# A change to a kernel

A Trainium2 kernel in raw Bass. Each change is traced through the code before it is run; then its result is given, and at the end why.

## The inputs

From the reference program:

~~~python
D_MODEL = 1024
BATCH = 1
SEQ = 512
DEPTH = 2
DEC_BATCH = 8
DEC_SEQ = 8
PAST_LEN = 2048
PAGE_SIZE = 128
N_A_LAYERS = DEPTH // 2
N_B_LAYERS = DEPTH - N_A_LAYERS
GROUP_SIZE = 16
N_GROUPS = D_MODEL // GROUP_SIZE
STATE_DIM = 64
HEAD_DIM = 64
N_Q_HEADS = D_MODEL // HEAD_DIM
N_KV_HEADS = max(1, N_Q_HEADS // 8)
Q_PER_KV = N_Q_HEADS // N_KV_HEADS
WINDOW = 128
WIN_BUF = min(WINDOW, PAST_LEN)
ATTN_SCALE = 1.0 / math.sqrt(HEAD_DIM)
PEER_HEADS = 8
N_KEYS = 128
N_EXPERTS = N_KEYS * N_KEYS
PEER_TOPK = 16
PEER_DKEY = 256
PEER_DHALF = PEER_DKEY // 2
PEER_BLOCK = 128
EPS = 1e-5
kernel_name = 'yoco_s5_swa_sink_peer_step'
~~~

The reference program's inputs, by name, type and shape:

~~~text
x_prompt: float32 [1, 512, 1024]
x_sample: float32 [8, 8, 1024]
state_ssm_re: float32 [1, 8, 64, 64]
state_ssm_im: float32 [1, 8, 64, 64]
cache_k_win: float32 [8, 128, 2, 64]
cache_v_win: float32 [8, 128, 2, 64]
norm_mix: float32 [2, 1024]
norm_ffn: float32 [2, 1024]
norm_kv: float32 [1024]
norm_final: float32 [1024]
ssm_lam_re: float32 [1, 64, 64]
ssm_lam_im: float32 [1, 64, 64]
ssm_log_dt: float32 [1, 64]
ssm_b_re: float32 [1, 64, 64, 16]
ssm_b_im: float32 [1, 64, 64, 16]
ssm_c_re: float32 [1, 64, 16, 64]
ssm_c_im: float32 [1, 64, 16, 64]
ssm_d: float32 [1, 1024]
ssm_w_glu: float32 [1, 1024, 2048]
w_kv: float32 [1024, 256]
w_q: float32 [1, 1024, 1024]
attn_sinks: float32 [1, 16]
w_o: float32 [1, 1024, 1024]
peer_w_q: float32 [2, 1024, 2048]
peer_sub_keys: float32 [2, 8, 2, 128, 128]
peer_u: float32 [2, 16384, 1024]
peer_v: float32 [2, 16384, 1024]
~~~

## The kernel

This version passes the check below. Parts that the changes do not touch are left out, as marked.

~~~python
from contextlib import ExitStack
import concourse.bass as bass
from concourse import mybir
ALU = mybir.AluOpType
ACT = mybir.ActivationFunctionType
AX = mybir.AxisListType
F32 = mybir.dt.float32
BF16 = mybir.dt.bfloat16
I32 = mybir.dt.int32
U32 = mybir.dt.uint32
P = 128
D = 1024
KT = D // P
SEQ, NSEQ, STEPS = 512, 8, 8
TOK = SEQ + NSEQ * STEPS
FULL = SEQ // P
TILES = FULL + 1
LAST = TOK - SEQ
Q = 8
CH = SEQ // Q
NC = CH + NSEQ
G, GS, SD = 64, 16, 64
PAIRS = G // 2
BLK = Q * GS
HEADS, NKEY, TOPK = 8, 128, 16
QH, KVH, HD = 16, 2, 64
QPK = QH // KVH
WIDE = P + LAST
SCALE = HD ** -0.5
EPS = 1e-5
NEG = -1.0e30
LOWEST = -3.0e38
PI = 3.141592653589793
class Chain:
    def __init__(self, eng, sem):
        self.eng, self.sem, self.n = eng, sem, 0
    def __call__(self, ins):
        ins.then_inc(self.sem, 1)
        self.n += 1
        self.eng.wait_ge(self.sem, self.n)
    def reset(self):
        self.eng.sem_clear(self.sem)
        self.n = 0
class Steps:
    def __init__(self, eng, sem):
        self.eng, self.sem, self.n = eng, sem, 0
    def __call__(self, ins):
        ins.then_inc(self.sem, 1)
        self.n += 1
    def settle(self):
        self.eng.wait_ge(self.sem, self.n)
# ... lines 52 to 61 stand in the diff
        self.packed = tile == FULL
        first = 16 * layer + 8 * group + 2 * pair
        self.heads = (first, first + 1) if self.packed else (first + i,)
        self.dve_rows = LAST_ROWS if number == SLOTS - 1 else DVE_ROWS if number in SHARED and not self.packed else ()
        self.rows = [k for k in range(TOPK) if k not in self.dve_rows]
        self.first = self.packed or i == 0
        self.last = self.packed or i == 1
def all_slots():
    out = []
    for layer in range(2):
        for group in range(2):
            for pair in range(HEADS // 2):
                last = layer and pair == HEADS // 2 - 1
                for tile in ((2, FULL, 3) if last else (2, 3, FULL)) if group else (0, 1):
                    out += [Slot(len(out) + i, layer, group, pair, tile, i) for i in range(1 if tile == FULL else 2)]
    return out
SLOT = all_slots()
PE_DONE = [sum(len(s.rows) for s in SLOT[:j]) for j in range(SLOTS + 1)]
DVE_DONE = [TOPK * j - PE_DONE[j] for j in range(SLOTS + 1)]
BLOCKS = [sum(s.last for s in SLOT[:j]) for j in range(SLOTS + 1)]
FIRST_USE = {q: min(j for j in range(SLOTS) if q in SLOT[j].heads) for q in range(32)}
LAST_USE = {q: max(j for j in range(SLOTS) if q in SLOT[j].heads) for q in range(32)}
TURNED_IN = {FIRST_USE[q] - 3: q for q in range(2, 32)}
COPIED_IN = {FIRST_USE[q] - 2: q for q in range(2, 32)}
LATE_IN = {51: 3, 52: FULL}
QUERY_AT = (0, 2, 4, 6, 10, 12, 14, 15)
GLU_AT = [(j, k) for j in range(2, 10) for k in range(TOPK) if j not in TURNED_IN or k not in QUERY_AT]
GLU_STEP = {at: n for n, at in enumerate(GLU_AT)}
GATE_IN = {(3, 1): 0, (4, 1): 1, (5, 1): 2, (7, 1): 3, (8, 1): 4, (9, 1): 5}
MIX_IN = {(3, 10): 0, (4, 10): 1, (6, 2): 2, (7, 10): 3, (8, 10): 4, (10, 1): 5}
NORM_IN = {10: 2, 11: 3, 12: 4, 30: 5, 31: 6, 48: 7, 50: 8, 51: 9}
FINAL_IN = {54: 0, 56: 1, 70: 2, 71: FULL}
FINALS = (0, 1, 2, FULL, 3)
def turned_before(q, half):
    return 2 * q + half + (6 if q > 25 else 4)
def turned_by(j):
    late = {0: 2, 1: 4, 54: 57, 55: 57, 56: 58}
# ... lines 99 to 104 stand in the diff
    return j > 0 and not (SLOT[j].first and k < 2)
class Plan:
    def __init__(self):
        self.tensor, self.scalar, self.vector, self.bank = {}, {}, {}, {}
        self.at = 0
    def put(self, table, at, step):
        table.setdefault(divmod(at, TOPK), []).append(step)
        return at
    def room(self, at):
        j, k = divmod(at, TOPK)
        if j in TURNED_IN and j not in (49, 50):
# ... lines 116 to 122 stand in the diff
        for i in range(pieces):
            while len(self.tensor.get(divmod(self.at, TOPK), ())) >= self.room(self.at):
                self.at += 1
            self.put(self.tensor, self.at, name + (i,))
        return self.at
    def by_scalar(self, name, pieces, earliest=0):
        return self.put(self.scalar, self.task(name, pieces, earliest) + 3, name)
    def by_vector(self, name, pieces, earliest=0):
        return self.put(self.vector, self.task(name, pieces, earliest) + 2, name)
def turn_rows(plan, name, n, earliest):
    for half in range(2):
# ... lines 134 to 140 stand in the diff
    plan.put(plan.vector, at + 5, ("refine", tile))
    plan.put(plan.scalar, at + 7, ("shrink", tile))
    return at + 9
def softmax_steps(plan, name, tile, steps, peak, free):
    start = max(peak + 2, free)
    for n, i in enumerate(steps):
        plan.put(plan.scalar, start + n, (name + "exp", tile, i))
    total = plan.put(plan.vector, start + len(steps) + 1, (name + "sum", tile, steps[0] // 4))
    return start + len(steps), {i: plan.put(plan.scalar, total + 2 + n, (name + "scale", tile, i))
                                for n, i in enumerate(steps)}
def attend(plan, group):
    first = 2 * group
    tiles = (first, first + 1)
    ready = {}
    if group == 0:
        for k in range(KT):
            plan.put(plan.scalar, TOPK * 12 + 4 + 7 * k, ("wqa", 0, k))
            plan.put(plan.scalar, TOPK * 15 + 9 + k // 2, ("wkv", k))
        plan.put(plan.vector, TOPK * 13 + 15, ("pad",))
        x0 = turn_rows(plan, "ax", 0, norm_steps(plan, 0, 16))
        kv = plan.by_scalar(("kv", 0), 4, x0 + 2)
        kt = plan.by_scalar(("kt", 0), 1, kv + 2)
        x1 = turn_rows(plan, "ax", 1, norm_steps(plan, 1, 17))
        kv = plan.by_scalar(("kv", 1), 4, x1 + 2)
        last = 1
    else:
        for k in range(KT):
            plan.put(plan.scalar, TOPK * 32 + 4 + 7 * k, ("wqa", 1, k))
        x2 = turn_rows(plan, "ax", 2, norm_steps(plan, 2, 34))
        kv = plan.by_scalar(("kv", 2), 4, x2 + 2)
        kt = plan.by_scalar(("kt", 2), 1, kv + 2)
        x3 = turn_rows(plan, "ax", 3, norm_steps(plan, 3, 36))
        kv = plan.by_scalar(("kv", 3), 4, x3 + 2)
        x4 = turn_rows(plan, "ax", 4, norm_steps(plan, 4, 37))
        plan.by_scalar(("kt", 3), 1, kv + 2)
        kv = plan.by_scalar(("kv", 4), 4, x4 + 2)
        plan.put(plan.vector, x4 + 8, ("clear",))
        last = 4
    for i in range(QPK):
        turned = plan.by_scalar(("q", group, i), 4)
        if i == 0:
            plan.by_scalar(("kt", last), 1, kv + 2)
        for t in tiles if i else ():
            ready[t, i - 1] = plan.by_vector(("s", t, i - 1), 1)
    for t in tiles:
        ready[t, QPK - 1] = plan.by_vector(("s", t, QPK - 1), 1, turned + 2)
    free, peak, scaled = 0, 0, {}
    for g in range(2):
        for t in tiles:
            for a in range(2):
                peak = plan.put(plan.vector, max(peak, ready[t, 4 * g + 3]) + 1, ("max", t, g, a))
            peak = plan.put(plan.vector, peak + 1, ("peak", t, g))
            free, done = softmax_steps(plan, "", t, range(4 * g, 4 * g + 4), peak, free)
            scaled.update({(t, i): at for i, at in done.items()})
    for g in range(2):
        for t in tiles:
            for i in range(4 * g, 4 * g + 4):
                plan.by_scalar(("pt", t, i), 1, scaled[t, i] + 2)
        if group and g == 0:
            pairs = plan.put(plan.scalar, turned + 2, ("pairs",))
            for half in range(2):
                bank = plan.by_scalar(("kb", half), 1)
# ... lines 203 to 205 left out
            _, scores = softmax_steps(plan, "s", FULL, range(4), peak + 2, free + 2)
# ... lines 207 to 219 left out
def whole_plan():
    plan = Plan()
    for slot in (10, 11, 12):
        turn_rows(plan, "xt", NORM_IN[slot], TOPK * slot + 9)
    added = output_steps(plan, *attend(plan, 0))
    assert added[0] < TOPK * 30 + 2 and added[1] < TOPK * 31 + 2, added
    for slot in (30, 31):
        turn_rows(plan, "xt", NORM_IN[slot], TOPK * slot + 9)
# ... lines 228 to 240 left out
def build(nc, io):
    with ExitStack() as ctx:
# ... lines 243 to 303 left out
        QT = area(24064, QPK, 2 * P + LAST)
        KZ = area(26624, KVH, SEQ)
# ... lines 306 to 310 left out
        SB = area(9216, NSEQ, WIDE)
# ... lines 312 to 354 left out
        ps = ctx.enter_context(nc.psum_tensor("ps", [P, 8, 512], F32))
# ... lines 356 to 463 left out
        def _(sp):
# ... lines 465 to 518 left out
            for n, row in enumerate((4, 1)):
                sp.dma_start(GCOL[:, n, :], io["gains"][row, :].rearrange("(k p) -> p k", p=P),
# ... lines 521 to 570 left out
        def _(dve):
# ... lines 572 to 760 left out
            def halves(j, step):
                for i in range(2):
# ... lines 763 to 777 left out
                    else:
                        if i == 0:
                            route.settle()
                        last = dve.max_index(at[:, 8:16], v[:, 8:16], sc2)
                if step == 4:
                    last.then_inc(halved, 1)
# ... lines 784 to 822 left out
            def dot(j, k):
# ... lines 824 to 828 left out
                else:
                    x = x_rows(SLOT[j].tile)
# ... lines 831 to 839 left out
            def add_row(j, k):
                g, done = TOPK * j + k, DVE_DONE[j] + SLOT[j].dve_rows.index(k)
                t = SLOT[j].tile
                dve.wait_ge(weights, j + 1)
                if done:
                    dve.wait_ge(rows_added, done)
                if BLOCKS[j]:
                    dve.wait_ge(flushed, BLOCKS[j])
                dve.wait_ge(v_in[g % RING], 16 * (g // RING + 1))
                dve.scalar_tensor_tensor(H[:, t, :], VROWS[:, g % RING, :], av[:, j % 2, k:k + 1], H[:, t, :],
                                         ALU.mult, ALU.add).then_inc(rows_added, 1)
            def flush(j):
                t = SLOT[j].tile
                dve.wait_ge(products, PE_DONE[j + 1])
                dve.wait_ge(rows_added, DVE_DONE[j + 1])
                dve.tensor_tensor(H[:, t, :], H[:, t, :], ps[:, 0:2, :].rearrange("p a b -> p (a b)"), ALU.add)\
                   .then_inc(flushed, 1)
            def final_square(t, n):
                dve.wait_ge(flushed, BLOCKS[max(j for j in range(SLOTS) if SLOT[j].tile == t) + 1])
# ... lines 859 to 885 left out
                                         MASK.rearrange("p (h n) -> p h n", n=P)[:, h[0]:2, :].unsqueeze(1)
                                         .to_broadcast([P, KVH, len(h), P]), ALU.mult, ALU.add).then_inc(emptied_by(task), 1)
            def row_max(t, g, a):
                for i in range(4 * g, 4 * g + 4):
                    await_emptied(dve, ("s", t, i))
                x = PROBS[:, t % 2, a, halves_of(t)[0]:2, 4 * g:4 * g + 4, :].rearrange("p h i n -> p i h n")
                c(dve.tensor_reduce(mx[:, t % 2, 0, 8 * g + a:8 * g + 8:2], x, AX.XY, ALU.max))
            def peak(m, sink, done):
                c(dve.tensor_tensor(m[:, 0, :], m[:, 0, :], sink, ALU.max))
                c(dve.tensor_tensor(m[:, 1, :], sink, m[:, 0, :], ALU.subtract))
                dve.tensor_scalar(m[:, 0, :], m[:, 0, :], -1.0, None, ALU.mult).then_inc(done, 1)
            def inverse(m, done):
                c(dve.tensor_tensor(m[:, 2, :], m[:, 2, :], m[:, 3, :], ALU.add))
                dve.reciprocal(m[:, 2, :], m[:, 2, :]).then_inc(done, 1)
            def add_output(t, b):
                task = "wo", t, b
                rows = H[0:tokens(t), t, b * 512:(b + 1) * 512]
                await_filled(dve, task)
                dve.tensor_tensor(rows, rows, ps[0:tokens(t), bank_of(task), :], ALU.add).then_inc(emptied_by(task), 1)
            def sample_mask(r):
                task = "ss", r
                await_filled(dve, task)
                dve.wait_ge(smask_in, 16)
                dve.scalar_tensor_tensor(SB[:, 2 * r:2 * r + 2, :],
                                         ps[:, bank_of(task), 0:2 * WIDE].rearrange("p (a b) -> p a b", a=2), SCALE,
                                         SMASK[:, 2 * r:2 * r + 2, :], ALU.mult, ALU.add).then_inc(emptied_by(task), 1)
            def sample_peak():
                for r in range(4):
                    await_emptied(dve, ("ss", r))
                c(dve.tensor_reduce(mx[:, 2, 0, 0:NSEQ], SB, AX.X, ALU.max))
                peak(mx[:, 2, :, 0:NSEQ], sinks[:, QH:QH + 1].to_broadcast([P, NSEQ]), s_peaks)
            def attend(name, *at):
                if name == "s":
                    mask_scores(*at)
                elif name == "wo":
                    add_output(*at)
                elif name == "mean":
                    attention_mean(*at)
                elif name == "refine":
                    attention_refine(*at)
                elif name == "pad":
                    dve.memset(KZ, 0.0).then_inc(padded, 1)
                elif name == "max":
                    row_max(*at)
                elif name == "peak":
                    t, g = at
                    peak(mx[:, t % 2, :, 8 * g:8 * g + 8], sinks[:, 8 * g:8 * g + 8], peaks)
                elif name == "sum":
                    t, g = at
                    dve.wait_ge(exps_of, quarter(t, g) + 1)
                    inverse(mx[:, t % 2, :, 8 * g:8 * g + 8], inverses)
                elif name == "clear":
                    for half in range(2):
                        await_filled(dve, ("ax", FULL, half))
                    dve.memset(QBD, 0.0).then_inc(cleared, 1)
                elif name == "ss":
                    sample_mask(*at)
                elif name == "smax":
                    sample_peak()
                else:
                    dve.wait_ge(s_exps, 1)
                    inverse(mx[:, 2, :, 0:NSEQ], s_inverses)
# ... lines 948 to 955 stand in the diff
                    if j < SLOTS - 1 and k < 5:
                        merge(j + 1, k)
                    if j < SLOTS - 1 and 5 <= k < 10:
                        name_experts(j + 1, k - 5)
                    if 1 < j < SLOTS - 2 and 10 <= k < 15:
# ... lines 961 to 968 stand in the diff
                    attend(*step)
                if j in NORM_IN:
                    n = NORM_IN[j]
                    if k == 2:
                        if n % TILES == FULL:
                            dve.wait_ge(twice, 16 * (n // TILES + 1))
                        if n < TILES:
                            dve.wait_ge(mixed, 2 * n)
                        else:
                            await_both(dve, "wo", n % TILES)
                        mean_square(n)
                    if k == 5:
                        refine(n)
                    if k == 6:
                        if n >= TILES:
                            dve.wait_ge(router_gain_in, 32)
                        normalise(n)
                if j in FINAL_IN:
                    if k == 5:
                        dve.wait_ge(gainf_in, 16)
                        final_square(FINAL_IN[j], tokens(FINAL_IN[j]))
                    if k == 9:
                        final_scale(FINAL_IN[j], tokens(FINAL_IN[j]))
                if j == 0:
                    first_slot(k)
            def first_slot(k):
                if k == 7:
                    mix_whole(1)
                if k == 8:
                    mean_square(1)
                if k == 9:
                    refine(1)
                    normalise(1)
            def second_slot(k):
                if k < 5:
                    halves(2, k)
                elif k < 10:
                    merge(2, k - 5)
                elif k < 13:
                    name_experts(2, k - 10)
                elif k == 13:
                    name_experts(2, 3)
                    name_experts(2, 4)
                elif k == 14:
                    halves(3, 0)
                    halves(3, 1)
                    halves(3, 2)
                else:
                    halves(3, 3)
                    halves(3, 4)
            def slots():
                for j in range(SLOTS):
                    for k in range(TOPK):
                        dot(j, k)
                        between(j, k)
                weigh(SLOTS - 1)
                for k in SLOT[-1].dve_rows:
                    add_row(SLOTS - 1, k)
                flush(SLOTS - 1)
            def route_first(j):
                for step in range(5):
                    halves(j, step)
# ... lines 1031 to 1051 left out
        def _(act):
# ... lines 1053 to 1138 left out
            def to_psum(j):
                s = SLOT[j]
# ... lines 1141 to 1163 left out
            def diagonal(j, k):
                s = SLOT[j]
                if k not in s.rows:
                    return
                i = s.rows.index(k)
                g = PE_DONE[j] + i
                if i == 0:
                    act.wait_ge(weights, j + 1)
                if g > 3:
                    act.wait_ge(products, g - 3)
                act.activation(DIAG[:, g % 4, :], (fold if s.packed else ident)[:, :], ACT.Copy,
                               scale=av[:, j % 2, k:k + 1]).then_inc(diags, 1)
# ... lines 1176 to 1199 left out
            def copy_keys(t):
# ... lines 1201 to 1206 left out
                for a in range(KVH):
                    rows = slice(a * HD, a * HD + HD)
                    last = act.copy(KZ[rows, a, t * P:(t + 1) * P], ps[rows, bank_of(task), 0:P])
                last.then_inc(emptied_by(task), 1)
# ... lines 1211 to 1222 left out
            def copy_weighed(t, r):
                task = "pv", t, r
                await_filled(act, task)
                for a in range(KVH):
                    rows = slice(a * HD, a * HD + HD)
                    last = act.copy(QT[rows, 2 * r:2 * r + 2, columns(t)],
                                    ps[rows, bank_of(task), a * 2 * P:(a + 1) * 2 * P].rearrange("p (i n) -> p i n", i=2))
                last.then_inc(emptied_by(task), 1)
# ... lines 1231 to 1249 left out
            def copy_weighed_sample(half):
                task = "sv", half
                await_filled(act, task)
                for a in range(KVH):
                    rows = slice(a * HD, a * HD + HD)
                    out = QT[rows, :, 2 * P:2 * P + LAST].rearrange("p i (b s) -> p i b s", s=STEPS)
                    last = act.copy(out[:, :, 4 * half:4 * half + 4],
                                    ps[rows, bank_of(task), :].rearrange("p (b a i s) -> p a i b s", b=4, a=2, s=STEPS)[:, a])
                last.then_inc(emptied_by(task), 1)
            def square(t):
                act.wait_ge(flushed, BLOCKS[max(j for j in range(PER_LAYER) if SLOT[j].tile == t) + 1])
# ... lines 1261 to 1275 left out
            def exponentials(t, i):
# ... lines 1277 to 1281 left out
                for a in range(KVH):
                    at = slice(2 * i + a, 2 * i + a + 1)
                    x = PROBS[:, t % 2, a, h[0]:2, i, :]
                    last = act.activation(x, x, ACT.Exp, bias=m[:, 0, at], accum_out=m[:, 2, at])
                if i % 4 == 3:
                    last.then_inc(exps_of, 1)
            def scale_probs(t, i):
                m, h = mx[:, t % 2], halves_of(t)
                act.wait_ge(inverses, quarter(t, i // 4) + 1)
                for a in range(KVH):
                    x = PROBS[:, t % 2, a, h[0]:2, i, :]
                    last = act.activation(x, x, ACT.Copy, scale=m[:, 2, 2 * i + a:2 * i + a + 1])
                last.then_inc(probs, 1)
            def sample_exponentials(r):
# ... lines 1296 to 1299 left out
                for b in (2 * r, 2 * r + 1):
                    last = act.activation(SB[:, b, :], SB[:, b, :], ACT.Exp, bias=m[:, 0, b:b + 1], accum_out=m[:, 2, b:b + 1])
                if r == 3:
                    last.then_inc(s_exps, 1)
# ... lines 1304 to 1321 left out
                    copy_buffered_keys(*at)
                elif name == "pairs":
                    pair_queries()
                elif name == "sp":
                    copy_sample_probs(*at)
                elif name == "sv":
                    copy_weighed_sample(*at)
                elif name == "square":
                    square(*at)
                elif name == "root":
                    attention_root(*at)
                elif name == "shrink":
                    shrink(*at)
                elif name == "wkv":
                    scale_kv_weights(*at)
                elif name == "wqa":
                    scale_query_weights(*at)
                elif name == "exp":
                    exponentials(*at)
                elif name == "scale":
                    scale_probs(*at)
                elif name == "sexp":
                    sample_exponentials(at[1])
                else:
                    scale_sample_probs(at[1])
            def beside(j, k):
                if k == 9 and j in TURNED_IN:
                    q = TURNED_IN[j]
                    turned_copy_of(q, 0, query_columns(q), turned_before(q, 1))
                if k == 2 and j in COPIED_IN:
                    q = COPIED_IN[j]
                    turned_copy_of(q, 1, query_columns(q), turned_before(q, 2))
                if k == 2 and j - 1 in LATE_IN:
                    late_copies(LATE_IN[j - 1])
                if k == 3 and j == 1:
                    sc_copy(2)
                if k == 6 and 0 < j < SLOTS - 2:
                    sc_copy(j + 2)
                if k == 8 and j < SLOTS - 1:
                    softmax(j + 1)
                if (j, k) in GATE_IN:
                    sigmoid_half(GATE_IN[j, k])
                if k == 3 and j in NORM_IN:
                    root(NORM_IN[j])
                if k == 7 and j in FINAL_IN:
                    final_root(FINAL_IN[j], tokens(FINAL_IN[j]))
                if k == 10 and j == 0:
                    root(1)
                    xt_copy(1)
                    for q, half in ((0, 0), (0, 1), (1, 0)):
                        turned_copy_of(q, half, columns(1), 2 * q + half + 5)
                if k == 0 and j == 1:
                    turned_copy_of(1, 1, columns(1), 8)
                for step in PLAN.scalar.get((j, k), ()):
                    attend(*step)
            def final_root(t, n):
                act.wait_ge(last_ms, FINALS.index(t) + 1)
                act.activation(rt[0:n, t, 1:2], rt[0:n, t, 0:1], ACT.Sqrt).then_inc(last_root, 1)
            def slots():
                for j in range(SLOTS):
                    if j > 1 and SLOT[j].first:
                        to_psum(j)
# ... lines 1384 to 1395 stand in the diff
            act.wait_ge(states_out, 32)
            for q in range(2):
                for half in range(2):
                    turned_copy_of(q, half, columns(0), 2 * q + half + 1)
                sc_copy(q)
            softmax(0)
            sigmoid_whole(1)
            to_psum(1)
            act.wait_ge(fold_in, 16)
            slots()
            final_root(3, P)
        @block.tensor
        def _(pe):
            pe.wait_ge(ident_in, 16)
            pe.wait_ge(normed, Q)
            for r, groups in enumerate(UR):
                if r >= 4:
                    pe.wait_ge(turned_out, r - 3)
                for i, g in enumerate(groups):
                    mm = pe.transpose(ps[:, r % 4, i * NC:(i + 1) * NC], XN[0:NC, g, :, :].rearrange("p s j -> p (s j)"), ident[0:NC, 0:NC])
                mm.then_inc(turned, 1)
            pe.wait_ge(ends_copied, 2)
            for r, (ri, q0) in enumerate(WR):
                n = NU + r
                pe.wait_ge(e_ready, ri + 1)
                pe.wait_ge(turned_out, n - 3)
                for i in range(4):
                    mm = pe.transpose(ps[:, n % 4, i * P:(i + 1) * P], E[:, ri, q0 + i, :], ident[:, :])
                mm.then_inc(turned, 1)
            pe.wait_ge(turned_out, NU + NW)
            for r, pairs in enumerate(VR):
                if r >= 4:
                    pe.wait_ge(v_act, 4 * (r - 3))
                half = len(pairs) // 2
                for i, q in enumerate(pairs):
                    for g2 in range(2):
                        b, j = 2 * (r % 4) + i // half, 2 * (i % half) + g2
                        mm = pe.matmul(ps[:, b, j * NC:(j + 1) * NC],
                                       WIN[:, q, g2, :, :].rearrange("p r n -> p (r n)"), U[:, 2 * q + g2, :],
                                       start=True, stop=True)
                mm.then_inc(v_ready, 1)
            pe.wait_ge(c_paired, 4)
            pe.wait_ge(v_act, 4 * len(VR))
            for b in range(2):
                for q in range(16 * b, 16 * b + 16):
                    out = ps[:, 4 + b, q % 16 * 2 * GS:(q % 16 + 1) * 2 * GS]
                    for ri in range(2):
                        pe.matmul(out, E[:, ri, q, :], CPAIR[:, ri, q, :], start=(ri == 0 and q % 16 == 0), stop=False,
                                  skip_group_check=True)
                if b == 0:
                    pe.wait_ge(skip_made, 1)
                pe.matmul(ps[:, 4 + b, :], ident[0:GS, :], SKIP[:, 32 * b:32 * b + 32, :].rearrange("p g j -> p (g j)"),
                          start=False, stop=True, skip_group_check=True).then_inc(k_ready, 1)
            pe.wait_ge(k_in, 16 * (Q - 1))
            pe.wait_ge(k_copied, 2)
            def within_chunks(r):
                for i in range(8):
                    out = ps[0:NC, 2 + 2 * (r % 3) + i % 2, (i // 2) * BLK:(i // 2 + 1) * BLK]
                    mm = pe.matmul(out, U[:, 8 * r + i, :], K[:, :, 8 * r + i, :], start=(i < 2), stop=(r >= 3 and i > 5),
                                   skip_group_check=True)
                return mm
            def turn_z(kt):
# ... lines 1458 to 1523 left out
            def late_queries(tile, k):
# ... lines 1525 to 1529 left out
                for m in (2 * k, 2 * k + 1):
                    part, kt = divmod(m, KT)
# ... lines 1532 to 1535 left out
            def scores(j):
                s = SLOT[j]
# ... lines 1538 to 1547 left out
            def add_product(j, k):
                s = SLOT[j]
                if k not in s.rows:
                    return
                i, g = s.rows.index(k), TOPK * j + k
                if s.first and i == 0 and BLOCKS[j]:
                    pe.wait_ge(flushed, BLOCKS[j])
                pe.wait_ge(diags, PE_DONE[j] + i + 1)
                pe.wait_ge(v_in[g % RING], 16 * (g // RING + 1))
                for half in range(2):
                    mm = pe.matmul(ps[:, half, :], DIAG[:, (PE_DONE[j] + i) % 4, :],
                                   VROWS[:, g % RING, half * 512:(half + 1) * 512],
                                   start=(s.first and i == 0), stop=False, skip_group_check=True)
                mm.then_inc(products, 1)
# ... lines 1562 to 1681 left out
                if piece == 0:
                    await_emptied(pe, ("sp", half))
                    await_emptied(pe, ("sp", 2 + half))
                    await_emptied(pe, ("kv", FULL))
                for n in (2 * piece, 2 * piece + 1):
                    b, out = 4 * half + n, ps[:, bank, n * P:(n + 1) * P]
                    pe.matmul(out, VBUF[:, b, :], PTB[:, b, :], start=True, stop=False)
                    mm = pe.matmul(out, VT[0:LAST, FULL, :], PTN[0:LAST, b, :], start=False, stop=True)
                end(mm, task, piece == 1)
            def attend(name, *at):
                if name in ("xt", "ax"):
                    turn(name, *at)
                elif name == "kv":
                    keys_values(*at)
                elif name == "kt":
                    turn_keys(at[0])
                elif name == "q":
                    attention_queries(*at)
                elif name == "s":
                    attention_scores(*at[:2])
                elif name == "pt":
                    turn_probs(*at[:2])
                elif name == "pv":
                    weigh_values(*at)
                elif name == "wo":
                    output(*at)
                elif name == "kb":
                    turn_buffered_keys(at[0])
                elif name == "ss":
                    sample_scores(at[0])
                elif name == "sp":
                    turn_sample_probs(at[0])
                else:
                    weigh_sample_values(*at)
            def beside(j, k):
                if k == 0 and j == 1:
                    queries(1, 1, columns(1), 7, range(KT))
                if j in TURNED_IN and k in QUERY_AT:
                    q = TURNED_IN[j]
                    if k == 0:
                        if q < 8:
                            pe.wait_ge(xt_copied, 2)
                        else:
                            await_both(pe, "xt", {1: FULL, 2: TILES + 1, 3: TILES + (2 if q < 26 else FULL)}[q // 8])
                    half, first = divmod(2 * QUERY_AT.index(k), KT)
                    queries(q, half, query_columns(q), turned_before(q, half), range(first, first + 2))
                if j in LATE_IN:
                    late_queries(LATE_IN[j], k)
                if k == 0 and j == 1:
                    scores(2)
                if k == 4 and 0 < j < SLOTS - 2:
                    scores(j + 2)
                if (j, k) in GLU_STEP:
                    n, kt = divmod(GLU_STEP[j, k], KT)
                    n, value = divmod(n, 2)
                    if kt == 0:
                        pe.wait_ge(mixed if value else gated, n + 2)
                    mm = gate_part(2 + n // 2, 7 if value else 6, n % 2, 0 if value else D, kt)
                    if kt == KT - 1:
                        mm.then_inc(value_ready if value else gate_mm, 1)
                for step in PLAN.tensor.get((j, k), ()):
                    attend(*step)
# ... lines 1744 to 1754 stand in the diff
                    gate_part(0, bank, b, at, kt)
            pe.wait_ge(glu_late_in, 16)
            for bank, b, at in banks:
                for kt in range(4, KT):
                    mm = gate_part(0, bank, b, at, kt)
                if b:
                    mm.then_inc(value_ready if at == 0 else gate_mm, 1)
            gate_bank(1, 3, 0, D)
            pe.wait_ge(gated, 1)
            xt(0, range(KT))
            pe.wait_ge(xt_copied, 1)
            for q in range(2):
                for half in range(2):
                    queries(q, half, columns(0), 2 * q + half, range(KT))
                scores(q)
            gate_bank(1, 4, 1, D).then_inc(gate_mm, 1)
            pe.wait_ge(mixed, 1)
            for b in range(2):
                mm = gate_bank(1, b, b, 0)
            mm.then_inc(value_ready, 1)
            pe.wait_ge(gated, 2)
            xt(1, range(KT))
            pe.wait_ge(xt_copied, 2)
            for q, half in ((0, 0), (0, 1), (1, 0)):
                queries(q, half, columns(1), 2 * q + half + 4, range(KT))
            slots()
        @block.gpsimd
        def _(pool):
            c = Chain(pool, s_pool)
            pool.wait_ge(gain_in, 16)
            pool.wait_ge(b_in, 16)
            for g2 in range(2):
                rows = slice(SD * g2, SD * g2 + SD)
                gain = GAIN0[rows, :].rearrange("p (q g j) -> p g q j", g=2, j=GS)[:, g2]
                for ri in range(2):
                    pool.tensor_tensor(BRAW[rows, ri], BRAW[rows, ri], gain, ALU.mult).then_inc(b_scaled, 1)
            pool.wait_ge(bc_in, 32)
            pool.wait_ge(skip_gain_in, 16)
            c(pool.tensor_tensor(dsk, dsk, dskip_gain, ALU.mult))
            pool.wait_ge(normed, Q)
            pool.memset(CPAIR, 0.0).then_inc(pair_cleared, 1)
            pool.wait_ge(ident_in, 16)
            pool.tensor_tensor(SKIP, ident[0:GS, 0:GS].unsqueeze(1).to_broadcast([GS, G, GS]),
                               dsk.unsqueeze(2).to_broadcast([GS, G, GS]), ALU.mult).then_inc(skip_made, 1)
            pool.memset(K[:, 0:4], 0.0).then_inc(zeroed, 1)
            pool.wait_ge(k_ready, 2)
            pool.memset(K[0:SD, 4], 0.0).then_inc(zeroed, 1)
            pool.wait_ge(ca_ready, 2)
            pool.memset(K[0:2 * GS, 5], 0.0).then_inc(zeroed, 1)
            pool.memset(K[0:GS, 6], 0.0).then_inc(zeroed, 1)
            def gather_u(j, k):
                g = TOPK * j + k
                if k == 0:
                    pool.wait_ge(eid_ready, j + 1)
                if g >= RING:
                    pool.wait_ge(dots, g + 1 - RING)
                pool.indirect_dma_start(UROWS[:, g % RING, :], None, io[f"peer_u{SLOT[j].layer}"],
                                        bass.IndirectOffsetOnAxis(ap=eid[:, j % 4, k:k + 1], axis=0))\
                    .then_inc(u_in[g % RING], 16)
            def gather_v(j, k):
                g = TOPK * j + k
                if g >= RING:
                    before, row = divmod(g - RING, TOPK)
                    if row in SLOT[before].rows:
                        pool.wait_ge(products, PE_DONE[before] + SLOT[before].rows.index(row) + 1)
                    else:
                        pool.wait_ge(rows_added, DVE_DONE[before] + SLOT[before].dve_rows.index(row) + 1)
                pool.indirect_dma_start(VROWS[:, g % RING, :], None, io[f"peer_v{SLOT[j].layer}"],
                                        bass.IndirectOffsetOnAxis(ap=eid[:, j % 4, k:k + 1], axis=0))\
                    .then_inc(v_in[g % RING], 16)
# ... lines 1825 to 1834 stand in the diff
        a = np.moveaxis(a.reshape(*a.shape[:-2], PAIRS, 2, SD), (-2, -1), (0, 1))
        return a.reshape(P, *a.shape[2:])
    f = {k: np.asarray(v) for k, v in inp.items()}
    x = np.concatenate([f["x_prompt"].reshape(SEQ, D), f["x_sample"].reshape(TOK - SEQ, D)])
    lam = [f["ssm_lam_re"][0], f["ssm_lam_im"][0], np.broadcast_to(f["ssm_log_dt"][0][:, None], (G, SD))]
    row, col = np.arange(P)[:, None], np.arange(2 * P)[None, :]
    seen = (row + P - col >= 0) & (row + P - col < P)
    masks = np.concatenate([np.where(seen & (col >= P), 0.0, NEG), np.where(seen, 0.0, NEG)], 1).astype(np.float32)
    step, b, col = (row % STEPS)[:, :, None], np.arange(NSEQ)[None, :, None], np.arange(WIDE)[None, None, :]
    new = col - P
    seen = np.where(new < 0, step + P - col < P, (new // STEPS == b) & (new % STEPS <= step))
    smask = np.where(seen, 0.0, NEG).astype(np.float32)
    out = {
        "x": x,
        "ident": np.eye(P, dtype=np.float32),
        "fold": np.tile(np.eye(LAST, dtype=np.float32), (2, 2)),
        "gains": np.concatenate([f["norm_mix"], f["norm_ffn"], f["norm_kv"][None], f["norm_final"][None]]),
        "s5par": np.stack([states(a) for a in lam], 1),
        "s5b": np.stack([states(f[n][0].transpose(2, 0, 1)).transpose(0, 2, 1) for n in ("ssm_b_re", "ssm_b_im")], 1),
        "s5c": np.stack([states(f[n][0].transpose(1, 0, 2)).transpose(0, 2, 1) for n in ("ssm_c_re", "ssm_c_im")], 1),
        "h0": np.stack([states(f[n][0]) for n in ("state_ssm_re", "state_ssm_im")], 1),
        "dskip": f["ssm_d"][0].reshape(G, GS).T,
        "w_glu": f["ssm_w_glu"][0],
        "iota": np.broadcast_to(np.arange(TOPK, dtype=np.float32), (P, TOPK)),
        "peer_wq": f["peer_w_q"],
        "w_q": f["w_q"][0].reshape(D, KVH, QPK, HD).transpose(0, 2, 1, 3).reshape(D, D),
        "w_o": f["w_o"][0].reshape(KVH, QPK, HD, D).transpose(1, 0, 2, 3).reshape(D, D),
        "w_kv": f["w_kv"],
        "k_buf": f["cache_k_win"].reshape(NSEQ, P, KVH * HD),
        "v_buf": f["cache_v_win"].reshape(NSEQ, P, KVH * HD),
        "masks": masks, "smask": smask,
        "sinks": np.concatenate([np.broadcast_to(f["attn_sinks"][0].reshape(KVH, QPK).T.reshape(1, QH), (P, QH)),
                                 np.repeat(f["attn_sinks"][0], STEPS)[:, None]], 1),
        "keys": f["peer_sub_keys"].transpose(0, 4, 1, 2, 3).reshape(2, P, 2 * HEADS, NKEY),
        "peer_u0": f["peer_u"][0], "peer_u1": f["peer_u"][1],
        "peer_v0": f["peer_v"][0], "peer_v1": f["peer_v"][1],
    }
    return {k: np.ascontiguousarray(v) for k, v in out.items()}
_OUTS = {"hs": (P, 2, NSEQ, PAIRS), "hf": (P, 2, PAIRS), "y": (TOK, D), "kv_p": (P, 2 * P), "kv_s": (2, NSEQ, P, P)}
_SCRATCH = {"kern": (G, GS, (2 * Q - 1) * GS)}
def kernel(**inputs):
    import numpy as np
    import concourse.bacc as bacc
    from concourse.bass_utils import run_bass_kernel_spmd
    nc = bacc.Bacc("TRN2", target_bir_lowering=False, num_devices=1)
    arrays = {f"in_{k}": v for k, v in _laid_out(inputs).items()}
    io = {k[3:]: nc.dram_tensor(k, v.shape, mybir.dt.from_np(v.dtype), kind="ExternalInput").ap()
          for k, v in arrays.items()}
    for k, shape in _OUTS.items():
        io[k] = nc.dram_tensor(f"out_{k}", shape, F32, kind="ExternalOutput").ap()
    for k, shape in _SCRATCH.items():
        io[k] = nc.dram_tensor(k, shape, F32, kind="Internal").ap()
    build(nc, io)
    got = run_bass_kernel_spmd(nc, [arrays], core_ids=[0]).results[0]
    def groups(a):
        a = np.moveaxis(a.reshape(2, SD, *a.shape[1:]), (0, 1), (-2, -1))
        return a.reshape(*a.shape[:-3], G, SD)
    hs, hf, y, kvp, kvs = (got[f"out_{k}"] for k in ("hs", "hf", "y", "kv_p", "kv_s"))
    return (y[:SEQ].reshape(1, SEQ, D), y[SEQ:].reshape(NSEQ, STEPS, D),
            groups(hf[:, 0])[None, None], groups(hf[:, 1])[None, None],
            kvp[:, :P].reshape(1, P, KVH, HD), kvp[:, P:].reshape(1, P, KVH, HD),
            groups(hs[:, 0])[None], groups(hs[:, 1])[None],
            kvs[0].reshape(NSEQ, P, KVH, HD), kvs[1].reshape(NSEQ, P, KVH, HD))
~~~

## The check

Each version is built for the chip and then run in the instruction-level simulator with its race detector on. The run must end, and the outputs must be finite and agree with the reference within bounds. A version can fail by a data race, a semaphore race, a deadlock, NaN or inf, wrong values, a read of memory that it has not written, or a refusal by the build. The simulator fills memory that was never written with NaN and refuses most reads of bytes that still belong to an earlier tile.

## Change 1, to the kernel above

~~~diff
--- before.py
+++ after.py
@@ -52,10 +52,11 @@
 RING = 6
 PER_LAYER = 36
 SLOTS = 2 * PER_LAYER
-DVE_ROWS = (5, 9, 15)
+DVE_ROWS = (5, 9, 13)
 LAST_ROWS = (1, 3, 5, 7, 9, 11, 13)
 PAIR_ORDER = (0, 1, 2, 3, 3, 0, 1, 2)
 SHARED = range(2, 51)
+LAG = 2
 class Slot:
     def __init__(self, number, layer, group, pair, tile, i):
         self.layer, self.group, self.pair, self.tile, self.i = layer, group, pair, tile, i
@@ -99,6 +100,8 @@
     return late[j] if j in late else turned_before(max(SLOT[j].heads), 2)
 def wq_by(n):
     return 16 * (2 * (n + 1) - (n + 4) // 8)
+def behind(j, k):
+    return divmod(TOPK * (j - 1) + k - LAG, TOPK)
 def query_columns(q):
     return slice(0, P if q in (24, 25) else 2 * P + LAST * (q // 8 % 2))
 def x_in_psum(j, k):
@@ -116,7 +119,8 @@
             free = k not in QUERY_AT
         else:
             free = k % 2 == 1 or not SLOT[j - 1].packed and j not in LATE_IN
-        return free * (1 + (k in SLOT[j - 1].dve_rows))
+        at, row = behind(j, k)
+        return free * (1 + (row in SLOT[at].dve_rows))
     def task(self, name, pieces, earliest=0):
         self.bank[name] = len(self.bank) % 2, len(self.bank) // 2
         self.at = max(self.at, earliest)
@@ -134,7 +138,7 @@
         done = plan.by_scalar((name, n, half), 2, earliest)
     return done
 def norm_steps(plan, tile, slot):
-    at = TOPK * slot + 1
+    at = TOPK * slot + LAG
     plan.put(plan.scalar, at, ("square", tile))
     plan.put(plan.vector, at + 2, ("mean", tile))
     plan.put(plan.scalar, at + 3, ("root", tile))
@@ -948,8 +952,8 @@
             def between(j, k):
                 if k == 0 and j > 0:
                     weigh(j - 1)
-                    if j > 1 and SLOT[j - 2].last:
-                        flush(j - 2)
+                if k == LAG - 1 and j > 1 and SLOT[j - 2].last:
+                    flush(j - 2)
                 if j == 1:
                     second_slot(k)
                 else:
@@ -961,8 +965,9 @@
                         halves(j + 2, k - 10)
                 if j < SLOTS - 1 and k == 12:
                     invert(j + 1)
-                if j > 0 and k in SLOT[j - 1].dve_rows:
-                    add_row(j - 1, k)
+                at, row = behind(j, k)
+                if at >= 0 and row in SLOT[at].dve_rows:
+                    add_row(at, row)
                 if (j, k) in MIX_IN:
                     mix_half(MIX_IN[j, k])
                 for step in PLAN.vector.get((j, k), ()):
@@ -1384,12 +1389,13 @@
                     if j:
                         gelu(j - 1)
                     for k in range(TOPK):
-                        if j:
-                            diagonal(j - 1, k)
+                        at, row = behind(j, k)
+                        if at >= 0:
+                            diagonal(at, row)
                         beside(j, k)
                 gelu(SLOTS - 1)
-                for k in range(TOPK):
-                    diagonal(SLOTS - 1, k)
+                for k in range(TOPK + LAG):
+                    diagonal(*behind(SLOTS, k))
             sigmoid_whole(0)
             root(0)
             xt_copy(0)
@@ -1744,11 +1750,12 @@
             def slots():
                 for j in range(SLOTS):
                     for k in range(TOPK):
-                        if j:
-                            add_product(j - 1, k)
+                        at, row = behind(j, k)
+                        if at >= 0:
+                            add_product(at, row)
                         beside(j, k)
-                for k in range(TOPK):
-                    add_product(SLOTS - 1, k)
+                for k in range(TOPK + LAG):
+                    add_product(*behind(SLOTS, k))
             banks = [(6 + b, b, D) for b in range(2)] + [(b, b, 0) for b in range(2)]
             for bank, b, at in banks:
                 for kt in range(4):
@@ -1825,10 +1832,11 @@
             for j in range(SLOTS):
                 for k in range(TOPK):
                     gather_u(j, k)
-                    if j:
-                        gather_v(j - 1, k)
-            for k in range(TOPK):
-                gather_v(SLOTS - 1, k)
+                    at, row = behind(j, k)
+                    if at >= 0:
+                        gather_v(at, row)
+            for k in range(TOPK + LAG):
+                gather_v(*behind(SLOTS, k))
 def _laid_out(inp):
     import numpy as np
     def states(a):
~~~

### Trace

1. The hunks in order.
 - `DVE_ROWS` changes from (5, 9, 15) to (5, 9, 13), and `LAG = 2` is new.
 - `behind(j, k)` gives the product row handled in step (j, k).
 - `room` takes its bonus from `behind`.
 - `norm_steps` moves by one step.
 - VectorE: `flush(j - 2)` moves from k=0 to k=1, and `add_row` goes by `behind`.
 - ScalarE `diagonal`, TensorE `add_product` and Pool `gather_v` go by `behind`, with tails of 18 steps.
 - Touched: PSUM banks 0 and 1, DIAG, VROWS, av, eid, H, and the semaphores products, rows_added, flushed, diags, v_in.

2. Does `behind` visit every row once?
 - (0,0) gives divmod(-18,16) = (-2,14), skipped. (1,1) gives -1, so (-1,15), skipped. (1,2) gives (0,0).
 - (40,0) gives (38,14), (40,1) gives (38,15), and (40,2) gives (39,0).
 - The tail `behind(SLOTS, k)` runs from (70,14) at k=0 through (71,0) at k=2 to (71,15) at k=17.
 - No row is lost or repeated, and all three loops share one order, so the counts in `PE_DONE`, `DVE_DONE` and `g % RING` stay right.
 - In `between` the test `at >= 0` comes before `SLOT[at]`.

3. VectorE rows. For slot j-2, row 13 falls at (j-1,15), before `flush(j - 2)` at (j,1).
 - The old row 15 would have come at (j,1), after the flush, which waits `rows_added, DVE_DONE[j + 1]` on its own queue. The move to 13 closes that.
 - The last slot's rows (1, 3, ..., 13) are added after the loop, before `flush(71)`. Slots 51 to 70 have no VectorE rows.

4. Banks 0 and 1. `flush(j-2)` waits `products, PE_DONE[j-1]`, whose last row (j-2,15) is at TensorE step (j,1).
 - The next block's row 0 is at (j,2) and waits `flushed, BLOCKS[...]`, which the flush at (j,1) satisfies. An example is slot 17's successor 18: row 0 at (19,2), flush(17) at (19,1).
 - The Trainium skill's PSUM page says that two engines on one bank and quadrant collide; these two waits separate them in both directions.

5. The flush is now in the same step as its last product, where it used to be later. Can TensorE at (j,0) wait for VectorE at (j,1)? That would be a cycle.
 - A task waits for the task two back to empty its bank, and `by_vector` empties two steps after its last piece. The cycle needs that piece and a whole one-piece task both at (j-1,15), then the third at (j,0).
 - Room 2 at (j-1,15) needs slot j-1 outside the QUERY_AT branch and slot j-2 with VectorE rows; (j,0) must be free, and `SLOT[j-2].last` must hold.
 - For slot 15 and layer 0's second group the flush steps are j = 17, 19, 21, 22, 24, 26, 27, 29, 31, 32, 34, 36, 37.
 - Slots 18, 19, 23, 24, 28, 29, 33, 34, 37 turn queries. After packed slots 20, 25, 30, 35 even steps are not free and the bonus is absent. Only j=17 is left.

6. At j=17 the plan holds x0's turn: `norm_steps` returns (16,11), so ax pieces sit at (16,11) to (16,13), copied by ScalarE. The kv task starts no sooner than (17,2). No vector task is near, so no cycle.
 - In layer 1, j = 39, 43, 47 follow query slots, 41 and 45 are query slots, and 51 is in LATE_IN. Only j=49 passes. NORM_IN puts the end of attention there, with `xt` tasks of two pieces; the wo piece counts are left out. The needed single-piece pair is not visible.

7. GLU waits of TensorE at (j,0): value n=0 starts at (3,0) and needs `mix_whole(1)` from (0,7); n=1 starts at (4,0) and needs mix half 0 from (3,10); n=3 starts at (7,0) and needs half 2 from (6,2); n=4 starts at (8,0) and needs half 3 from (7,10). These are all earlier steps.

8. ScalarE. Can `diagonal(j-2, 15)` at (j,1) starve? It waits `products, g - 3`, an earlier TensorE step; weights from `weigh(j-2)` at (j-1,0) were already waited for at row 0. At (j,0) `weigh(j-1)` is due, of the other parity in `av[:, j % 2, ...]`. `gelu(j)` is issued on ScalarE in slot j+1, after the last diagonal of slot j-2 at (j,1). The bodies of gelu and weigh are left out, but the parity leaves both slots distinct.

9. Pool. At (j,1), `gather_u(j,1)` waits for dot (j-1,12), done. `gather_v(j-2,15)` waits for row (j-2,9), which is a VectorE row added at (j-1,11) where shared, done.
 - So flush(j-2) can be fed.
 - eid: (j-2,15) is read in slot j while `name_experts(j+1)` writes index (j+1)%4. Reuse hits j-3, whose last gather is at (j-1,1). Dot (j,4) has to follow `gather_u(j,4)`, which Pool issues only after earlier gather_v calls that waited for products past (j-3,15); so the gather had landed.

10. Norms and finals. `square` for tile 1 is at (17,2), after flush(15) at (17,1). Tile 2: flush(32) at (34,1), square at (34,2). Tile 3: flush(34) at (36,1), square at (36,2). The packed tile: flush(35) at (37,1), square at (37,2). ScalarE issues diagonal (15,15) at (17,1), ahead of its wait, so no cycle.
 - Finals: tile 2 at (70,5) after flush(68) at (70,1); packed at (71,5) after flush(69) at (71,1).

11. The plan's asserts. The bonus steps go from 5, 9, 15 to 7, 11, 15, as many per slot as before. The norms start one step later, so the end may move. The margin to `TOPK * 30 + 2` rests on left-out lines; nothing printed shows it exceeded.

12. Tail. `gelu(71)` waits for the dots of slot 71, whose gathers need only products such as (70,7), already issued. Then (70,14) and (70,15) come from av parity 0 while weigh(71) writes parity 1. The tails end together.

13. Weighing: no fault was reached. The riskiest new point is `flush` at (j,1) beside its own last product, closed by `dve.wait_ge(products, PE_DONE[j + 1])` and by the plan's room keeping TensorE at (j,0) from waiting on it. The residual risk is the schedule asserts and the j=49 boundary. The forecast is a pass.

Verdict before the run: it passes the check (chance of passing: 77 in 100).

### Result

The version passed the check. It also gave the right result on a Trainium2 chip.

## Why change 1 passed

A near version deadlocked:

~~~text
DeadlockException: Deadlock detected!
simulate(): machine quiescent with 15 timeline(s) still parked — deadlock:
  Core 0: PE waits for ACT, ACT waits for DVE, DVE waits for PE.
  Core 0: PE is stuck at I-16192 (Matmult, kernel.py:1527): turned_q_copied (Sem187) is 37 and must be >= 38. ACT I-10599 (TensorCopy, kernel.py:1143) would add 1, but comes 3 instructions after I-10594, where ACT is stuck; 32 more instructions would add to it.
  Core 0: ACT is stuck at I-10594 (Activation, kernel.py:1266): flushed (Sem203) is 17 and must be >= 18. DVE I-4590 (TensorTensor, kernel.py:859) would add 1, but comes 1 instruction after I-4589, where DVE is stuck; 22 more instructions would add to it.
[cut]
~~~

From that version to this one:

~~~diff
--- before.py
+++ after.py
@@ -139,5 +139,5 @@
     return done
 def norm_steps(plan, tile, slot):
-    at = TOPK * slot + 1
+    at = TOPK * slot + LAG
     plan.put(plan.scalar, at, ("square", tile))
     plan.put(plan.vector, at + 2, ("mean", tile))
~~~

The tight place is slot 34. There `queries(17, 0, ...)` runs on TensorE at (34,0) and needs `turned_before(17, 0)` = 2·17+0+4 = 38 copies. The 38th copy is q=16's second half, issued by ScalarE at (34,2), because `COPIED_IN` gives 36−2 = 34.

`flush(32)` at (34,1) waits for product (32,15), which TensorE issues at (34,1), after that query.

In the near version `square` of tile 2 stood at (34,1). It waits `BLOCKS[33]` = 18, ahead of the copy. ScalarE thus waited for `flush(32)`, VectorE for TensorE, and TensorE for ScalarE. The message shows this: `flushed` 17 of 18, `turned_q_copied` 37 of 38, the copy 3 instructions behind the stuck Activation, and the flush 1 instruction behind stuck VectorE.

With `at = TOPK * slot + LAG` the square falls at (34,2). In `beside`, `if k == 2 and j in COPIED_IN` precedes `for step in PLAN.scalar.get((j, k), ())`, so the copy is issued first. Before it, `diagonal(33, 0)` waits `weights, j + 1`, due from `weigh(33)` on VectorE at (34,0), ahead of the flush, and `products, g - 3`, met by row (32,11) at (33,13). The old kernel, with the square at (34,1), was protected: row 15 of slot 32 was a VectorE row, added at (33,15), so the last product was (32,14) at (33,14), and the flush stood at (34,0).

The deciding rule, from the code and confirmed by the message, is that each queue runs in order and no wait may precede work its signaller needs.

The trace in hindsight. Step 10 comes nearest: it places flush(32) at (34,1) and square at (34,2). Its reason, that diagonal (15,15) comes "ahead of its wait, so no cycle", closes only the diagonal path. It omits the query at (34,0) and the copy at (34,2). Step 5 asks the right question but follows only plan tasks and their banks, so slot 34 drops out. Step 13 repeats the gap: the plan's room does not govern the query at (34,0).

Step 9 is false at "waits for dot (j-1,12)": g+1−RING = 16j−4 dots end with (j-1,11). Step 12 is off by one at "(70,7)": `gather_u(71, 15)` follows `gather_v(70, 12)`, which waits for (70,6); only the later `gather_v(70, 13)` waits for (70,7). Neither slip changes the outcome.

Steps 6, 8 and 11 rest partly on left-out lines: the wo pieces, the gelu and weigh bodies, and the asserts. The pass settles the deadlock doubt at j=49 and the asserts.

To carry over. When a flush is moved later in a slot pipeline, follow each wait on it through every engine's in-order queue, including fixed-step work such as query copies issued behind that wait, and not only bank-sharing tasks.
